# A change to a kernel

A Trainium2 kernel in Tile. Each change is traced through the code before it is run; then its result is given, and at the end why.

## The inputs

From the reference program:

~~~python
D_MODEL = 1024
BATCH = 1
SEQ = 1024
DEPTH = 1
DEC_BATCH = 1
DEC_SEQ = 32
PAST_LEN = 2048
CHUNK = 64
A_HEADS = 16
A_KV_HEADS = 2
A_HEAD_DIM = 64
A_GROUP = A_HEADS // A_KV_HEADS
WINDOW = 128
WIN_CHUNKS = WINDOW // CHUNK
A_Q_W = A_HEADS * A_HEAD_DIM
A_KV_W = A_KV_HEADS * A_HEAD_DIM
NUM_BUCKETS = 32
MAX_DISTANCE = 128
B_HEADS = 8
B_KEY_DIM = 128
B_VAL_DIM = D_MODEL // B_HEADS
B_KEY_W = B_HEADS * B_KEY_DIM
B_VAL_W = B_HEADS * B_VAL_DIM
D_FF = 2816
CONV_W = 3
PLE_DIM = 256
EPS = 1e-6
NEG_INF = -1e30
_SPLIT_SIZES = (A_Q_W, A_KV_W, A_KV_W, B_KEY_W, B_KEY_W, B_VAL_W, B_VAL_W, D_MODEL, D_MODEL)
IN_COLS = sum(_SPLIT_SIZES)
SPLIT_POINTS = tuple(int(s) for s in np.cumsum(_SPLIT_SIZES)[:-1])
kernel_name = "hybrid_swa_hgrn2_convffn_stream_step"
_drawn_inputs = setup_inputs
def setup_inputs(seed: int = 0) -> dict:
    key = jax.random.key(seed)
    ks = jax.random.split(key, 32)
    f32 = jnp.float32
    def nrm(k, shape, scale):
        return jax.random.normal(k, shape, f32) * scale
    def gain(k, shape):
        return 1.0 + 0.05 * jax.random.normal(k, shape, f32)
    w_cache = min(WINDOW, PAST_LEN)
    return {
        "x_prompt": nrm(ks[0], (BATCH, SEQ, D_MODEL), 1.0),
        "x_sample": nrm(ks[1], (DEC_BATCH, DEC_SEQ, D_MODEL), 1.0),
        "cache_win_k": nrm(ks[2], (DEPTH, DEC_BATCH, w_cache, A_KV_HEADS, A_HEAD_DIM), 1.0),
        "cache_win_v": nrm(ks[3], (DEPTH, DEC_BATCH, w_cache, A_KV_HEADS, A_HEAD_DIM), 1.0),
        "state_hgrn": nrm(ks[4], (DEPTH, DEC_BATCH, B_HEADS, B_KEY_DIM, B_VAL_DIM), 0.5),
        "cache_ffn_conv": nrm(ks[5], (DEPTH, DEC_BATCH, CONV_W - 1, D_FF), 1.0),
        "p_prompt": nrm(ks[6], (DEPTH, BATCH, SEQ, PLE_DIM), 1.0),
        "p_sample": nrm(ks[7], (DEPTH, DEC_BATCH, DEC_SEQ, PLE_DIM), 1.0),
        "rel_bias_table": nrm(ks[8], (NUM_BUCKETS, A_HEADS), 0.5),
        "lb_logits": nrm(ks[9], (DEPTH + 1, B_KEY_W), 0.5),
        "g_pre_mix": gain(ks[10], (DEPTH, D_MODEL)),
        "w_in": nrm(ks[11], (DEPTH, D_MODEL, IN_COLS), D_MODEL ** -0.5),
        "attn_sinks": nrm(ks[12], (DEPTH, A_HEADS), 0.5),
        "g_hgrn_out": gain(ks[13], (DEPTH, B_VAL_DIM)),
        "w_br_a": nrm(ks[14], (DEPTH, A_Q_W, D_MODEL), A_Q_W ** -0.5),
        "w_br_b": nrm(ks[15], (DEPTH, B_VAL_W, D_MODEL), B_VAL_W ** -0.5),
        "w_out": nrm(ks[16], (DEPTH, D_MODEL, D_MODEL), D_MODEL ** -0.5),
        "g_post_mix": gain(ks[17], (DEPTH, D_MODEL)),
        "g_pre_ffn": gain(ks[18], (DEPTH, D_MODEL)),
        "w_up": nrm(ks[19], (DEPTH, D_MODEL, 2 * D_FF), D_MODEL ** -0.5),
        "w_conv": nrm(ks[20], (DEPTH, CONV_W, D_FF), CONV_W ** -0.5),
        "b_conv": nrm(ks[21], (DEPTH, D_FF), 0.02),
        "w_down": nrm(ks[22], (DEPTH, D_FF, D_MODEL), D_FF ** -0.5),
        "g_post_ffn": gain(ks[23], (DEPTH, D_MODEL)),
        "w_ple": nrm(ks[24], (DEPTH, PLE_DIM, D_MODEL), PLE_DIM ** -0.5),
        "w_ple_gate": nrm(ks[25], (DEPTH, D_MODEL, D_MODEL), D_MODEL ** -0.5),
    }
def setup_inputs(seed=0):
    import zlib
    import numpy as np
    out = dict(_drawn_inputs(seed))
    spreads = {}
    factors = {'attn_sinks': 8.0, 'b_conv': 4.99}
    for name, (base, spread) in spreads.items():
        noise = np.random.default_rng([zlib.crc32(name.encode()), seed]).standard_normal(out[name].shape)
        drawn = base * np.exp(spread * noise) if base else spread * noise
        out[name] = __import__('jax').numpy.asarray(drawn.astype(out[name].dtype))
    for name, factor in factors.items():
        out[name] = (out[name] * factor).astype(out[name].dtype)
    return out
~~~

## The kernel

This version passes the check below. Parts that the changes do not touch are left out, as marked.

~~~python
from contextlib import ExitStack, contextmanager
import numpy as np
import concourse.bass as bass
import concourse.tile as tile
from concourse import mybir
from concourse.masks import make_identity
from concourse._compat import with_exitstack
F32 = mybir.dt.float32
F32R = mybir.dt.float32r
I32 = mybir.dt.int32
AF = mybir.ActivationFunctionType
ALU = mybir.AluOpType
AX = mybir.AxisListType
P = 128
D = 1024
KT = 8
# ... lines 17 to 20 left out
T = 1056
GR = ((0, 384), (384, 384), (768, 288))
GMAX = 384
SO = 256
H = 264
G4 = tuple((H * g, H) for g in range(4))
M3 = 352
G3 = tuple((M3 * g, M3) for g in range(3))
T88 = ((0, 88), (88, 88), (176, 88))
T96 = ((0, P), (P, P), (2 * P, 96))
RUNS = ((-255, 15), (-90, 14), (-63, 13), (-45, 12), (-31, 11), (-22, 10), (-15, 9), (-11, 8),
# ... lines 32 to 34 left out
def bucket_rows():
    rows = np.zeros((32, 384), np.float32)
    for n, (lo, b) in enumerate(RUNS):
        hi = RUNS[n + 1][0] if n + 1 < len(RUNS) else 129
        rows[b, lo + 255:hi + 255] = 1.0
# ... lines 40 to 45 left out
def layer_kernel(
# ... lines 47 to 49 left out
    g_post_mix, g_pre_ffn, w_up, w_conv, b_conv, w_down, g_post_ffn, w_ple, w_ple_gate, buckets,
    y_prompt, y_sample, o_pk, o_pv, o_pstate, o_pconv, o_sk, o_sv, o_sstate, o_sconv,
):
# ... lines 53 to 55 left out
    wp = ctx.enter_context(tc.tile_pool(name="wp", bufs=1, side="left"))
    lctx = ExitStack()
    lp = lctx.enter_context(tc.tile_pool(name="lp", bufs=1, side="left"))
    dp = ctx.enter_context(tc.tile_pool(name="dp", bufs=1, space=bass.MemoryType.DRAM))
    n_names = [0]
    def nm(s):
        n_names[0] += 1
        return f"{s}_{n_names[0]}"
    def right(name, bufs=1):
        return tc.tile_pool(name=name, bufs=bufs, side="right", reuse_waits="tile")
    dma, gdma = nc.sync.dma_start, nc.gpsimd.dma_start
    V, S, G, E = nc.vector, nc.scalar, nc.gpsimd, nc.tensor
    def behind(*engines):
        st = ExitStack()
        for e in engines:
            ins = next((i for i in reversed(nc.cur_bb.bb.instructions) if i.engine == e.engine), None)
            if ins is not None:
                st.enter_context(tc.issue_after(ins))
        return st
    @contextmanager
    def held(e):
        cur = nc.cur_bb.bb.instructions
        ins = next(i for i in reversed(cur) if i.engine == e.engine)
        n = len(cur)
        yield
        for i in nc.cur_bb.bb.instructions[n:]:
            tc.add_manual_dep(i, ins.name, mybir.DependencyInfo(
                mybir.DependencyClass.NoSync, mybir.DependencyReason.DATA), reason="held")
# ... lines 84 to 99 left out
    rb_d = dp.tile([16, 24, 384], F32, name="rb_d")
    ya_d = [dp.tile([P, T], F32, name=f"ya_d{i}") for i in range(8)]
    yb_d = [dp.tile([P, T], F32, name=f"yb_d{i}") for i in range(8)]
    ta_d = [dp.tile([P, T], F32, name=f"ta_d{i}") for i in range(8)]
    tb_d = [dp.tile([P, T], F32, name=f"tb_d{i}") for i in range(8)]
    mx_d = [dp.tile([P, T], F32, name=f"mx_d{i}") for i in range(8)]
    xt_d = dp.tile([P, 8, T], F32, name="xt_d")
    t_d = [dp.tile([P, 4, 384], F32, name=f"t_d{j}") for j in range(4)]
    x1_d = dp.tile([P, 8, T], F32, name="x1_d")
    ple_d = dp.tile([P, 8, T], F32, name="ple_d")
    pc_d = [dp.tile([P, 2, 2, H], F32, name=f"pc_d{g}") for g in range(4)]
# ... lines 111 to 116 stand in the diff
    ws_d = dp.tile([4, P, 11, P], F32, name="ws_d")
    def ltile(part, g):
        n = GR[g][1]
        ts = [lp.tile([P, 4, n], F32R, tag=f"{part}{g}{a}", name=nm(part)) for a in range(2)]
        return [ts[k // 4][:, k % 4, :] for k in range(8)]
    def rows_cols(src, r0, c, n, kt):
        return src[0, r0:r0 + kt * P, c:c + n].rearrange("(k p) c -> p k c", p=P), kt, n
    def in_cols(c):
        return rows_cols(w_in, 0, c, P, KT)
# ... lines 126 to 137 left out
    plan += [rows_cols(w_br_a, 0, c * P, P, KT) for c in range(8)]
    plan += [rows_cols(w_br_b, 0, c * P, P, KT) for c in range(8)]
    plan += [rows_cols(w_out, 0, c * P, P, KT) for c in (*range(8), *range(8))]
    n_mix = len(plan)
    plan += [rows_cols(w_ple_gate, 0, c * P, P, KT) for c in (4, 5, 0, 1, 2, 3, 6, 7)]
    limit = [n_first]
    raws, ready, used = [], [], [0]
    def load_raw(tag="wr"):
        src, kt, n = plan[len(raws)]
        raws.append(wp.tile([P, kt, n], F32, tag=tag, name=nm("wr"), bufs={"wr": 2, "wb": 8}[tag]))
        dma(raws[-1][:], src)
    def load_next(at=None, lo_later=False):
        _, kt, n = plan[len(ready)]
        if len(raws) == len(ready):
            load_raw()
        raw = raws[len(ready)]
        if at is None:
            hi = wp.tile([P, kt, n], F32R, tag="wb", name=nm("wh"), bufs=8)
            lo = wp.tile([P, kt, n], F32R, tag="wb", name=nm("wl"), bufs=8)
        else:
            hi, lo = at if isinstance(at, tuple) else (at[:, 0], at[:, 1])
        if hi_on[0] == "act":
            S.copy(hi[:], raw[:])
        else:
            V.tensor_copy(hi[:], raw[:])
        ready.append((hi, lo))
        def low():
            V.tensor_tensor(lo[:], raw[:], hi[:].bitcast(F32), op=ALU.subtract)
        return low if lo_later else low()
    hi_on = ["act"]
    def next_w(ahead=2):
        while len(ready) < min(limit[0], used[0] + 1 + ahead):
            load_next()
        used[0] += 1
        return ready[used[0] - 1]
    def product(ps, w, wsl, xh, xl, ks, first=True, last=True):
        for n, (kw, kx) in enumerate(ks):
# ... lines 175 to 180 left out
    KS = tuple((k, k) for k in range(KT))
    def rsqrt_steps(pool, out, v, n):
# ... lines 183 to 187 left out
        for _ in range(3):
# ... lines 189 to 195 left out
    def rsqrt(pool, out, v, n):
        for _ in rsqrt_steps(pool, out, v, n):
            pass
    def split(hi, lo, src, scale=None):
        if scale is None:
            S.copy(hi, src)
            V.tensor_tensor(lo, src, hi.bitcast(F32), op=ALU.subtract)
        else:
            S.mul(hi, src, scale)
            V.scalar_tensor_tensor(lo, src, scale, hi.bitcast(F32), op0=ALU.mult, op1=ALU.subtract)
# ... lines 206 to 217 left out
    def load_x(dst, g, n, src_p, src_s):
# ... lines 219 to 221 left out
        r0 = GR[g][0] + n * P
        dma(dst[:], src_p[0, r0:r0 + P, :])
        return P
    def stream(blocks, small):
        m = 0
        for get_w, g, out in blocks:
            n = GR[g][1]
# ... lines 229 to 249 left out
    def gate_out(dst, put=dma):
        def out(g, b):
            o, n = GR[g]
            t = gtile()
            S.activation(t[:, :n], b[:, :n], AF.Tanh, scale=0.5)
            put(dst[:, o:o + n], t[:, :n])
        return out
    def norm_rows(rs, tiles, out):
        n = sum(m_ for _, m_ in tiles)
# ... lines 259 to 266 left out
    with right("ap") as ap:
# ... lines 268 to 336 left out
        def q_out(i):
            def out(g, b):
# ... lines 339 to 345 left out
                V.scalar_tensor_tensor(qa[64:128, :n], b[0:64, :n], -0.125, qa[0:64, :n].bitcast(F32),
                                       op0=ALU.mult, op1=ALU.subtract)
                S.mul(qb[64:128, :n], b[64:128, :n], -0.125)
                V.scalar_tensor_tensor(qb[0:64, :n], b[64:128, :n], -0.125,
                                       qb[64:128, :n].bitcast(F32), op0=ALU.mult, op1=ALU.subtract)
# ... lines 351 to 370 left out
        def scores(i, j):
# ... lines 372 to 376 left out
            for h, q in enumerate(qs[i, g]):
# ... lines 378 to 396 left out
        def turn(i, j):
# ... lines 398 to 402 left out
            for a, (_, kc, kn) in enumerate(tl):
# ... lines 404 to 408 left out
            else:
                sl = [(kn, slice(a * 256, a * 256 + 2 * m_)) for a, (_, _, kn) in enumerate(tl)]
# ... lines 411 to 416 left out
        def values(i, js):
# ... lines 418 to 420 left out
            for x, j in enumerate(js):
# ... lines 422 to 424 left out
                for a, (vt_, _, kn) in enumerate(tl):
# ... lines 426 to 439 left out
        def h_sums(k):
# ... lines 441 to 444 left out
            V.tensor_tensor(b11, b11, b12, op=ALU.subtract)
            V.tensor_tensor(b12, b12, b22, op=ALU.subtract)
            V.tensor_tensor(b22, b22, b11, op=ALU.add)
            V.tensor_tensor(b21, b21, b22, op=ALU.subtract)
            for j, b in enumerate((b22, b12, b11, b21)):
                gdma(t_d[j][:, k, :], b)
        with tc.tile_pool(name="np", bufs=1, side="right", reuse_waits="tile") as np_:
            def load_tile(xt, g, n):
                if g == 2 and n < 2:
                    t = wp.tile([P, D], F32, tag="wr", name=nm("x"), bufs=2)
                else:
                    t = np_.tile([P, D], F32, tag="x", name=nm("x"), bufs=4)
                xt.append((t, load_x(t, g, n, x_prompt, x_sample)))
            def squares(ss, t, rows, n):
                sq = wp.tile([P, D], F32, tag="wb", name=nm("sq"), bufs=8)
                S.activation(sq[:rows], t[:rows], AF.Square, accum_out=ss[:rows, n:n + 1])
            def stat_group(g, xt, ss=None):
                rs = np_.tile([P, 3], F32, tag="rs", name=nm("rs"), bufs=3)
                if ss is None:
# ... lines 464 to 466 left out
                    for n, (t, rows) in enumerate(xt):
                        squares(ss, t, rows, n)
                V.tensor_scalar(ss[:], ss[:], 1.0 / D, EPS, op0=ALU.mult, op1=ALU.add)
                for _ in rsqrt_steps(np_, rs[:], ss[:], 3):
# ... lines 471 to 476 left out
            def x_cols(g, xt, k):
                n_ = GR[g][1]
                b = tr_bank()
                for n, (t, rows) in enumerate(xt):
                    E.transpose(b[:, n * P:n * P + rows], t[:rows, k * P:(k + 1) * P],
                                ident[:rows, :rows])
                if g == 1:
                    xc = np_.tile([P, GMAX], F32, tag="xc", name=nm("xc"), bufs=8)
                else:
                    if k == 0:
                        xgs.append(np_.tile([P, 3 * KT * P], F32, tag="xg", name="xg2"))
# ... lines 488 to 494 stand in the diff
                norm_rows(rs, row_tiles(g), rb[:, :GR[g][1]])
                return rb
            def h_part(g, k, rb, xc):
                n_ = GR[g][1]
                h = np_.tile([P, GMAX], F32, tag="h", name=nm("h"), bufs=2)
                o_, i_, r_ = h[:, :n_], xc[:, :n_] if g else xc[:], rb[:, :n_]
# ... lines 501 to 503 left out
                return lambda: split(La[g][k], Lb[g][k], h[:, :n_])
            def vector_rows():
# ... lines 506 to 508 left out
                for r, a, n in ((0, g_post_mix, 8), (8, g_pre_ffn, 8), (16, g_post_ffn, 8),
                                (24, lb_logits, 16)):
                    gdma(gv[r:r + n], a.rearrange("o (r p) -> (o r) p", p=P))
                gdma(gv[40:41], g_hgrn_out)
                cv = np_.tile([88, P], F32, name="cvrows")
                gdma(cv[0:66], w_conv[0].rearrange("j (r p) -> (j r) p", p=P))
                gdma(cv[66:88], b_conv.rearrange("o (r p) -> (o r) p", p=P))
                cr = np_.tile([44, P], F32, name="crows")
                gdma(cr[:], cache_ffn_conv[0, 0].rearrange("j (r p) -> (j r) p", p=P))
# ... lines 518 to 523 left out
            def derived():
# ... lines 525 to 528 left out
                V.tensor_tensor(e[:, 0, :], l0, m[:], op=ALU.subtract)
                V.tensor_tensor(e[:, 1, :], l1, m[:], op=ALU.subtract)
# ... lines 531 to 544 left out
                gdma(nsink[:], attn_sinks.to_broadcast([P, 16]))
                V.tensor_scalar(nsink[:], nsink[:], -1.0, None, op0=ALU.mult)
            def bias_rows():
                tb = np_.tile([32, 16], F32, name="tb")
                oh = gtile()[:32]
                gdma(tb[:], rel_bias_table)
                gdma(oh[:], buckets)
# ... lines 552 to 555 left out
            outs = (k_out, v_out, q_out(0))
            wz = np_.tile([P, 256], mybir.dt.bfloat16, name="wz")
            V.memset(wz[:], 0.0)
            def warm(n):
                b = o_bank()
                for _ in range(n):
                    with behind(E):
# ... lines 563 to 569 stand in the diff
                    b = (tr_bank, mm_bank, s_bank)[n]()
                    for k in range(4):
                        c = (4 * a + k) * P
                        with behind(E):
                            E.transpose(b[:, k * P:(k + 1) * P], t[:, c:c + P], ident[:])
                    copy = V.tensor_copy if e is V else S.copy
                    copy(xg[:, n, 4 * a:4 * a + 4, :], b[:].rearrange("p (k c) -> p k c", c=P))
            xt, rs, rb = ([], [], []), [], []
            for n in range(3):
                load_tile(xt[0], 0, n)
            rows = vector_rows()
            load_raw()
# ... lines 582 to 589 stand in the diff
                squares(ss, *xt[0][n], n)
                x_tile(n, (V, V) if n < 2 else (V, S))
            with behind(E):
                vectors(rows[:1])
            rs.append(stat_group(0, xt[0], ss))
            warm(16)
            with behind(V):
# ... lines 597 to 599 left out
            with behind(E):
                rb.append(rows_of(0, rs[0]))
            warm(12)
            xcs = [[xg[:, :, k, :] for k in range(KT)], [], []]
            banks = [[mm_bank() for _ in range(3)], [s_bank(), s_bank(), o_bank()]]
            LAG = (0, 2, 5)
            def step(u, g, k):
                product(banks[g][u][:, :GR[g][1]], ws[u], ALL, La[g], Lb[g], KS[k:k + 1], k == 0, k == KT - 1)
# ... lines 608 to 610 left out
            for m in range(3 * KT + 1):
                g, k = m // KT, m % KT
                if m < 3 * KT:
                    with behind(V) if m < KT else ExitStack():
                        parts = h_part(g, k, rb[g], xcs[g][k])
                    if 0 < m <= KT:
                        with behind(V):
                            late()
                    if m < KT:
# ... lines 620 to 622 left out
                    if g == 0:
                        if 1 < m < 5:
                            with behind(S):
                                squares(ss, *xt[1][m - 2], m - 2)
                        with behind(E, V, S):
                            while len(xcs[1]) < min(KT, 2 * (k - 2)):
                                xcs[1].append(x_cols(1, xt[1], len(xcs[1])))
                        if m > 4:
                            for _ in range(4):
                                with behind(V):
                                    next(chain, None)
                        if m == 7:
                            rb.append(rows_of(1, rs[1]))
                            while len(xcs[1]) < KT:
                                xcs[1].append(x_cols(1, xt[1], len(xcs[1])))
                    elif g == 1:
                        xcs[2].append(x_cols(2, xt[2], k))
                        if k == 1:
# ... lines 641 to 646 stand in the diff
                if m in (4, 5, 6):
                    with held(E):
                        dma(xt_d[:, :, (m - 4) * P:(m - 3) * P], xg[:, m - 4])
                if m == 2:
                    with behind(V):
                        lo_1()
                if m == 5:
                    with behind(V, S):
                        ws.append(next_w(0))
                if m == KT + 1:
                    vectors(rows[1:])
                    bias_rows()
                if m >= 1:
                    g, k = (m - 1) // KT, (m - 1) % KT
                    if g == 2 and k == 0:
                        banks.append([mm_bank() for _ in range(3)])
# ... lines 663 to 669 left out
                    if (g, k) == (0, KT - 1):
                        for u in (1, 2):
                            for k_ in range(KT - LAG[u], KT):
                                step(u, 0, k_)
                if m == KT + 3:
                    for b, out in zip(banks[0], outs):
                        out(0, b)
                if m == 2 * KT:
                    with behind(V), behind(G):
# ... lines 679 to 682 left out
        def pinned(f, *engines):
            with behind(*engines):
# ... lines 685 to 687 left out
        for i in range(8):
# ... lines 689 to 695 left out
            if i == 0:
                bias_load(0)
                for m, f in enumerate(v_rows + [cache_parts] + k_rows, 2):
# ... lines 699 to 704 left out
            for j in range(9):
                at = lo_ + (hi_ - lo_) * j // 9
                small.setdefault(at, []).append(lambda i=i, j=j: scores(i, j))
                small.setdefault(at + 3, []).append(lambda i=i, j=j: turn(i, j))
                if j % 2 or j == 8:
                    js = (8,) if j == 8 else (j - 1, j)
                    small.setdefault(at + 5, []).append(lambda i=i, js=js: values(i, js))
# ... lines 712 to 718 left out
        TH.append(tp.tile([P, 4, 384], F32R, tag=f"TH{j}", name=f"TH{j}"))
        TL.append(tp.tile([P, 4, 384], F32R, tag=f"TL{j}", name=f"TL{j}"))
        dma(TL[j][:].bitcast(F32), t_d[j][:])
    def t_split(j):
        for k in (0, 2):
            src = TL[j][:, k:k + 2, :].bitcast(F32)
            S.copy(TH[j][:, k:k + 2, :], src)
            V.tensor_tensor(TL[j][:, k:k + 2, :], src, TH[j][:, k:k + 2, :].bitcast(F32),
                            op=ALU.subtract)
# ... lines 728 to 740 left out
    SEQ = [tuple(range(8))] * (NB - 1) + [(0, 1, 4, 3, 6, 5, 2, 7)]
    raw_b, ready_b, gens_b, n_b = {}, [], {}, [0]
    def b_raw(u):
        raw_b[u] = []
        for c in BU[u]:
            t = wp.tile([P, KT, P], F32, tag="wb" if u % 2 else "wr", name=nm("wu"),
# ... lines 747 to 749 left out
    def b_parts(u):
        f1, f2 = raw_b.pop(u)
        ss = wp.tile([P, KT, P], F32, tag="wb", name=nm("sa"), bufs=8)
        s1, s3 = ss[:, 0:4, :], ss[:, 4:8, :]
        a11, a12, a21, a22 = f1[:, 0:4, :], f1[:, 4:8, :], f2[:, 0:4, :], f2[:, 4:8, :]
        def parts(src):
            t = wp.tile([P, 2, 4, P], F32R, tag="wb", name=nm("wt"), bufs=8)
            S.copy(t[:, 0], src)
            V.tensor_tensor(t[:, 1], src, t[:, 0].bitcast(F32), op=ALU.subtract)
            ready_b.append(t)
        parts(a11)
        V.tensor_tensor(s1, a21, a22, op=ALU.add)
        V.tensor_tensor(s3, a11, a21, op=ALU.add)
        V.tensor_tensor(a11, a11, s1, op=ALU.add)
        yield
        src = (None, a11, a12, s3, s1, a21, a22, a12)
# ... lines 766 to 793 left out
    with right("bp") as bp:
        def bt(tag, cols, bufs, dt=F32):
# ... lines 796 to 977 left out
        def tile_in(h, j):
# ... lines 979 to 983 left out
                d["S"] = bp.tile([P, P], F32, tag="S", name=nm("S"), bufs=3)
# ... lines 985 to 1004 left out
            new = bp.tile([P, P], F32, tag="S", name=nm("S"), bufs=3)
# ... lines 1006 to 1012 left out
            put = gdma if h == 7 else dma
# ... lines 1014 to 1043 left out
        def group_out(h, g):
            d = HD[h]
            o, n = GR[g]
# ... lines 1047 to 1052 left out
            (gdma if h == 7 else dma)(yb_d[h][:, o:o + n], sg[:, :n])
        NP = 22
        pieces, small = [], {}
        def at(m, f, *a):
            small.setdefault(m, []).append(lambda: f(*a))
        def t_split_late(j):
            with behind(S):
                t_split(j)
        for j, m in ((1, 0), (2, 2), (3, 3)):
            at(m, t_split_late, j)
        for h in range(8):
# ... lines 1064 to 1066 left out
            at(m0 + 11, decay, h)
            for g in range(3):
                at(m0 + 12 + 3 * g, factors, h, g)
            at(m0 + (14 if h else 16), k_turn, h, 0)
            at(m0 + (17 if h else 19), k_turn, h, 1)
            at(m1, v_turn, h, 0)
            at(m1 + 3, v_turn, h, 1)
            at(m1 + 6, k_turn, h, 2)
            at(m1 + 8, v_turn, h, 2)
            last = h == 7
            for j in range(9):
                t_in = m1 + 2 + (j if last else j * 3 // 2)
                at(t_in, tile_in, h, j)
                at(t_in + (1 if last else 2), tile_out, h, j)
            for g, m in enumerate((12, 13, 15) if last else (16, 18, 21)):
                at(m1 + m, group_out, h, g)
        def up_sums(u):
            a11, a12, a21, a22 = (rows_cols(w_up, 512 * r, c * DFF + u * P, P, 4)[0] for c in range(2) for r in range(2))
            for t, terms in zip(uw_d[u], ((a21, a22), (a11, a21), (a11, a21, a22), (a12, a11, a21, a22))):
                for n, src in enumerate(terms):
                    yield lambda t=t, src=src, n=n: gdma(t[:], src, **({"accum_op": ALU.add} if n else {}))
        def held_put(f):
            with held(E):
                f()
        for n, f in enumerate([*up_sums(1), *up_sums(2)]):
            at(24 + 6 * n, held_put, f)
        pieces += gate_unit(16, "La10") + gate_unit(17, "Lb10")
        at(len(pieces) - 14, load_raw)
        at(len(pieces) - 13, load_raw)
        for m, (run, ev) in enumerate(pieces[:-5]):
            run()
            if ev is not None:
# ... lines 1099 to 1110 left out
    def mt(tag, bufs):
        return mp.tile([P, H], F32, tag=tag, name=nm(tag), bufs=bufs)
    def load_split(src, hi, lo, g, k):
        o, n = G4[g]
        t = mt("ld", 14)
        dma(t[:], src[k][:, o:o + n])
        split(hi[g][k], lo[g][k], t[:])
    with right("mp") as mp:
# ... lines 1119 to 1124 left out
        for m, (run, ev) in enumerate(pieces[-5:]):
            run()
            if ev is not None:
                with behind(S):
# ... lines 1129 to 1135 left out
        lq = ctx.enter_context(
            tc.tile_pool(name="lq", bufs=1, side="left", reuse_waits="tile"))
        pt = ctx.enter_context(
            tc.tile_pool(name="pt", bufs=1, space=PSUM, reuse_waits="tile"))
        qctx = ExitStack()
        pq = qctx.enter_context(
            tc.tile_pool(name="pq", bufs=1, space=PSUM, reuse_waits="tile"))
# ... lines 1143 to 1152 left out
        for c in range(8):
            w = next_w(1 if c < 2 else 2)
            for g, (o, n) in enumerate(G4):
                ta = mt("ta", 4)
# ... lines 1157 to 1159 left out
                gdma(mx_d[c][:, o:o + n], ta[:])
                b_ = 4 * c + g
                for n_ in range(23 + 5 * b_, min(32, 28 + 5 * b_)) if b_ < 2 else ():
                    load_split(ya_d, Ra, Rb, n_ // 8, n_ % 8)
                if b_ in (1, 5):
                    with held(E):
                        load_raw()
                for n_ in range((b_ - 4) * 8 // 7, (b_ - 3) * 8 // 7) if b_ > 3 else ():
                    load_split(yb_d, Ya, Yb, n_ // 8, n_ % 8)
        Ra = [columns8(rp, 2 * g, "Ra") for g in range(4)]
        Rb = [columns8(rp, 2 * g + 1, "Rb") for g in range(4)]
        def p_cols(g):
# ... lines 1172 to 1177 left out
                dma(r[:n], p_prompt[0, 0, t0:t0 + n, :])
                if n < 88:
                    dma(r[n:88], p_sample[0, 0])
                for k in range(2):
                    E.transpose(bs[k][:, 88 * i:88 * i + 88], r[:88, k * P:(k + 1) * P],
                                ident[:88, :88])
# ... lines 1184 to 1189 stand in the diff
            w = next_w()
            for g, (o, n) in enumerate(G4):
                tb_ = mt("ta", 4)
                dma(tb_[:], tb_d[c][:, o:o + n])
                ma = mt("ma", 3)
                dma(ma[:], mx_d[c][:, o:o + n])
                b = block(w, ALL, Ya[g], Yb[g], KS, n)
# ... lines 1197 to 1202 stand in the diff
        rs = pool.tile([P, 3], F32, tag="nr", name=nm("nr"), bufs=2)
        V.memset(v[:], 1.0)
        for i, (c, m_) in enumerate(tiles):
            E.matmul(t[:m_, i:i + 1], sq[:, c:c + m_], ones[:], start=True, stop=True)
        for a, e_ in ((0, 2), (2, 3)):
            m_ = tiles[a][1]
# ... lines 1209 to 1213 left out
    where = (("l4", "l6", "l7", "r0", "r1", "r2", "l5"), ("r3", "r5", "r6", "l0", "l3", "l1", "r4"))
# ... lines 1215 to 1220 left out
    x1q = [[None, None] for _ in range(4)]
# ... lines 1222 to 1230 left out
    def x_load(g):
        if g > 1:
            t = page(lq, g - 2, [P, 8, H], "x")[:].bitcast(F32)
            x1q[g] = [t[:, 0:4, :], t[:, 4:8, :]]
            for i in range(2):
                gdma(x1q[g][i], xt_d[:, 4 * i:4 * i + 4, H * g:H * g + H])
            return
        for i in range(2):
            x1q[g][i] = oz.tile([P, 4, H], F32, tag="x4", name=nm("x4"), bufs=3)
            gdma(x1q[g][i][:], xt_d[:, 4 * i:4 * i + 4, H * g:H * g + H])
    def sums88(t, g, sq):
        for i in range(3):
            o = t[:88, 3 * (g % 2) + i:3 * (g % 2) + i + 1]
            for k, q in enumerate(sq):
                E.matmul(o, q[:, 88 * i:88 * i + 88], ones[:], start=k == 0, stop=k == len(sq) - 1)
    def pair_norm(p, scale, t=None, wait=False):
        sums = t is None
# ... lines 1248 to 1266 left out
        V.tensor_tensor(zz, zz, rb, op=ALU.mult)
        V.tensor_tensor(x[:], x[:], zz, op=ALU.add)
    def x1_scale(g, i):
        x = x1q[g][i]
        gdma(x1_d[:, 4 * i:4 * i + 4, H * g:H * g + H], x[:])
# ... lines 1272 to 1293 left out
    def build_ops(p):
        def at(j):
# ... lines 1296 to 1301 left out
        def part(j, src):
            t = at(j)
            S.copy(t[:, 0], src)
            V.tensor_tensor(t[:, 1], src, t[:, 0].bitcast(F32), op=ALU.subtract)
        part(0, b11)
        yield
        V.tensor_tensor(b11, b11, b12, op=ALU.subtract)
        V.tensor_tensor(b12, b12, b22, op=ALU.subtract)
        yield
        part(6, b22)
        V.tensor_tensor(b22, b22, b11, op=ALU.add)
# ... lines 1313 to 1315 left out
        V.tensor_tensor(b21, b21, b22, op=ALU.subtract)
# ... lines 1317 to 1325 left out
    def early_parts():
        raw = early(4, [P, 2, KT, P])
        for a, h in enumerate((0, DFF)):
            dma(raw[:, a], rows_cols(w_up, 0, h, P, KT)[0])
        yield
        f1, f2 = raw[:, 0], raw[:, 1]
# ... lines 1332 to 1334 left out
        def parts(src):
# ... lines 1336 to 1340 left out
            V.tensor_tensor(t[:, 1], src, t[:, 0].bitcast(F32), op=ALU.subtract)
            if n % 2 or n == 6:
                gdma(fw_d[n // 2][:, 0:n % 2 + 1], done[-1][:, 0:n % 2 + 1].bitcast(F32))
            done[0] += 1
        parts(a11)
        V.tensor_tensor(s1, a21, a22, op=ALU.add)
        yield
        V.tensor_tensor(a21, a11, a21, op=ALU.add)
        V.tensor_tensor(a11, a11, s1, op=ALU.add)
# ... lines 1350 to 1352 left out
        V.tensor_tensor(a12, a12, a11, op=ALU.add)
# ... lines 1354 to 1360 left out
        for c in range(2):
            raw = early(4 + c, [P, 2, 512])
# ... lines 1363 to 1369 left out
        t = [wp.tile([P, 2, 512], F32R, tag="wb", name=nm("wh"), bufs=8) for _ in range(2)]
# ... lines 1371 to 1391 left out
                t = wp.tile([P, KT, P], F32, tag="wr", name=nm("ple"), bufs=2)[:]
# ... lines 1393 to 1424 left out
            t = wp.tile([P, 2, 4, P], F32R, tag="wb", name=nm("wt"), bufs=8)
# ... lines 1426 to 1430 left out
            t1 = wp.tile([P, 2, 4, P], F32, tag="wb", name=nm("sa"), bufs=8)
# ... lines 1432 to 1442 left out
            s1 = wp.tile([P, 4, P], F32, tag="wb", name=nm("sa"), bufs=8)[:]
# ... lines 1444 to 1466 left out
                t = wp.tile([P, 2, 4, P], F32R, tag="wb", name=nm("wt"), bufs=8)
# ... lines 1468 to 1619 left out
    def up_unit(u):
# ... lines 1621 to 1676 left out
        for ps, steps in (((0,), order), ((1,), early)) if u == 0 else (((0, 1), order),):
            for n, (i, t, first, then) in enumerate(steps):
# ... lines 1679 to 1693 left out
                if ps == (1,) and n == 4:
                    with behind(E):
# ... lines 1696 to 1708 left out
    SETS = (("l4", "r3", "l6", "r5", "l7", "r6"), ("r0", "l0", "r1", "l3", "r2", "l1"))
    def page_at(s, shape, name):
        return page(lq if s[0] == "l" else rp, s[1:], shape, name)
    def to_parts(t, n, raw=None):
        src = t[:, 1, 0:n, :].bitcast(F32) if raw is None else raw
        S.copy(t[:, 0, 0:n, :], src)
        V.tensor_tensor(t[:, 1, 0:n, :], src, t[:, 0, 0:n, :].bitcast(F32), op=ALU.subtract)
    X = {}
    def x_in(i, q):
        j, p = divmod(q, 2)
        n = KC[j][1]
        t = X[i, p, j] = page_at(SETS[i % 2][q], [P, 2, 4, H], "X")
# ... lines 1721 to 1725 left out
    WS = ((A21,), (A11, A12, ALU.add), (A22,), (A11, A22, ALU.add),
          (A12, A22, ALU.subtract), (A21, A11, ALU.subtract), (A11,))
    NQ = 84
    W = {}
    def w_in_(q):
        i, c, j = q // 12, q // 3 % 4, q % 3
        k0, n = KC[j]
        tag = "wb" if q % 2 or i == 6 else "wr"
        raw = W[q] = wp.tile([P, 2, 4, P], F32, tag=tag, name=nm("wq"), bufs={"wb": 8, "wr": 2}[tag])
        if i == 0:
            dma(raw[:, 0, 0:n, :], ws_d[c][:, k0:k0 + n, :])
            return
        for a in range(len(WS[i]) // 2 + 1):
            r, h = WS[i][a]
            dma(raw[:, a, 0:n, :], dw[:, k0:k0 + n, r, h * 512 + c * P:h * 512 + c * P + P])
    def w_parts(q):
        i, n, raw = q // 12, KC[q % 3][1], W[q]
        t = W[q] = wp.tile([P, 2, 4, P], F32R, tag="wb", name=nm("wd"), bufs=8)
        src = raw[:, 0, 0:n, :]
        if len(WS[i]) > 1:
            with behind(V) if q < 3 else ExitStack():
                V.tensor_tensor(src, src, raw[:, 1, 0:n, :], op=WS[i][2])
        to_parts(t, n, src)
    def w_sum(k, a):
        dst = ws_d[:].rearrange("c p k e -> p k c e")[:, k]
        src = dw[:, k, (A21, A22)[a][0], (A21, A22)[a][1] * 512:(A21, A22)[a][1] * 512 + 512]
        src = src.rearrange("p (c e) -> p c e", e=P)
        with held(E):
            if a:
                gdma(dst, src, accum_op=ALU.add)
            else:
                gdma(dst, src)
# ... lines 1758 to 1771 left out
    def acc_page(s, name):
        return page_at(s, [P, 4, 2, H], name)[:].bitcast(F32)
# ... lines 1774 to 1806 left out
    def x2_norm(h):
# ... lines 1808 to 1810 left out
        with behind(V):
# ... lines 1812 to 1821 left out
    def x2_pages(h):
        s = SETS[1 - h]
        a = [page_at(s[n], [P, 4, 2, H], "x2") for n in range(4)]
        xh[h] = [a[k // 4][:, k % 4] for k in range(KT)]
        xl[h] = [a[2 + k // 4][:, k % 4] for k in range(KT)]
    def cols_of(t, k, h):
        return halves(t[:, k, :])[:, :, h, :]
    x1s = {}
    def x2_load(h, k):
        x1s[h, k] = ep.tile([P, 2, H], F32, tag="t", name=nm("x1"), bufs=4)
        dma(x1s[h, k][:], cols_of(x1_d, k, h))
    def x2_part(h, k):
        x1 = x1s.pop((h, k))
        ak = out_block(h, k)
# ... lines 1836 to 1849 stand in the diff
            x2_part(0, s - 3)
# ... lines 1851 to 1866 stand in the diff
            acc[key] = acc_page(s, "acc")
        for c in range(4):
            b = pf.tile([P, 2, 512], F32, tag="st", name=nm("st"), bufs=3)
            for j, (k0, n) in enumerate(KC):
                q, s = 12 * i + 3 * c + j, 3 * c + j
                if q == 2:
                    finish_up()
# ... lines 1874 to 1877 left out
                if i < 6 and a <= s < a + 6:
                    with held(E) if i == 0 else ExitStack():
# ... lines 1880 to 1887 left out
                        x_parts(i_, t - a)
                w = W.pop(q)
                for p in range(2):
                    x = X[i, p, j]
                    for k in range(n):
                        o = b[:, p, 0:H]
                        first, last = j == 0 and k == 0, j == 2 and k == n - 1
# ... lines 1895 to 1901 stand in the diff
                        x2_rows(0)
                if i == 6:
                    last_product(s)
            d_out(i, c, b[:, :, 0:H])
            if i == 2:
                square(0, 4 + c)
            elif i == 4:
# ... lines 1909 to 1918 left out
    def y_start(h, c):
        y = ep.tile([P, 2, H], F32, tag="t", name=nm("y"), bufs=4)
        pl = ep.tile([P, 2, H], F32, tag="pl", name=nm("pl"), bufs=2)
        with held(E):
# ... lines 1923 to 1926 left out
        S.activation(y, b, AF.Tanh, scale=0.5)
        V.scalar_tensor_tensor(y, y, 1.0, pl, op0=ALU.add, op1=ALU.mult)
        V.scalar_tensor_tensor(y, y, 0.5, a, op0=ALU.mult, op1=ALU.add)
# ... lines 1930 to 1938 left out
    def y_store(h, i0, m, fc):
        for a, b, t in y_spans(h):
            a_, b_ = max(a, i0), min(b, i0 + m)
            if a_ < b_:
                t += a_ - a
                dst = y_prompt[0, t:t + b_ - a_, fc] if t < 1024 else y_sample[0, t - 1024:t - 1024 + b_ - a_, fc]
                yield a_ - i0, b_ - i0, dst
    def y_done(h, c, y):
        fc = slice((c - 1) * P, (c + 1) * P)
        col = (c % 2) * P
        if h == 0 or c < 6:
            if c % 2 == 0:
                yrs[0] = ep.tile([P, 4, 256], F32, tag="yr", name=nm("yr"), bufs=3)
# ... lines 1952 to 1956 left out
            S.copy(yrs[0][:, :, col:col + P], t[:, :].rearrange("p (a b) -> p a b", b=P))
# ... lines 1958 to 1960 left out
            if c % 2:
                o = H * h
                dma(y_prompt[0, o:o + 256, fc].rearrange("(a p) c -> p a c", p=P), yrs[0][:, 0:2, :])
                for n in (2, 3):
                    for a, b, dst in y_store(h, P * n, P, fc):
                        dma(dst, yrs[0][a:b, n, :])
            return
        for p in range(2):
            if c % 2 == 0:
                yrs[p] = ep.tile([P, 4, 256], F32, tag="yr", name=nm("yr"), bufs=3)
            yr = yrs[p]
            t = tr_bank()
            for n in range(3):
                E.transpose(t[:88, n * P:(n + 1) * P], y[:, p, 88 * n:88 * n + 88], ident[:])
            o = H * (2 * p + h)
            f = 2 if o + H > 1024 else 3
            if (h, c, p) == (1, 7, 1):
                for n in range(2):
                    S.copy(yr[:88, n, col:col + P], t[:88, n * P:(n + 1) * P])
                    dma(y_prompt[0, o + 88 * n:o + 88 * n + 88, fc], yr[:88, n, :])
                S.copy(yr[:88, 2, col:col + P], t[:88, 2 * P:3 * P])
                S.dma_start(y_prompt[0, o + 176:1024, fc], yr[:56, 2, :])
                dma(y_sample[0, :, fc], yr[56:88, 2, :])
                continue
            S.copy(yr[:88, 0:3, col:col + P], t[:88, :3 * P].rearrange("p (a b) -> p a b", b=P))
            if c % 2:
                dma(y_prompt[0, o:o + 88 * f, fc].rearrange("(a p) c -> p a c", p=88), yr[:88, 0:f, :])
                if f < 3:
                    dma(y_prompt[0, o + 176:1024, fc], yr[:56, 2, :])
                    dma(y_sample[0, :, fc], yr[56:88, 2, :])
    WHOLE = (slice(None), slice(None), slice(None))
    g0 = len(ready) - 4
    gate_at = {c: g0 + n for n, c in enumerate((4, 5, 0, 1, 2, 3, 6, 7))}
    for h in range(2):
        for c in range(8):
            if h == 0:
                if c == 0:
                    gate_next()
                    load_raw()
                    gate_next()
                    load_raw()
                    x2_pages(1)
                if c in (2, 3):
                    gate_next(SETS[0][2 + c])
            wh, wl = ready[gate_at[c]]
# ... lines 2006 to 2008 left out
            for p in range(2):
                for k in range(KT):
# ... lines 2011 to 2013 left out
                    E.matmul(o, wl[:, k, :], a, start=False, stop=k == KT - 1)
# ... lines 2015 to 2020 left out
            if h == 0:
# ... lines 2022 to 2025 left out
                if c == 2:
                    with behind(E):
# ... lines 2028 to 2038 left out
_INS = ['x_prompt', 'x_sample', 'cache_win_k', 'cache_win_v', 'state_hgrn', 'cache_ffn_conv',
        'p_prompt', 'p_sample', 'rel_bias_table', 'lb_logits', 'g_pre_mix', 'w_in', 'attn_sinks',
        'g_hgrn_out', 'w_br_a', 'w_br_b', 'w_out', 'g_post_mix', 'g_pre_ffn', 'w_up', 'w_conv',
        'b_conv', 'w_down', 'g_post_ffn', 'w_ple', 'w_ple_gate']
# ... lines 2043 to 2045 left out
def build(shapes):
# ... lines 2047 to 2049 left out
    for i, shape in enumerate(_OUTS):
        args.append(nc.dram_tensor(f"out_{i}_dram", shape, F32, kind="ExternalOutput").ap())
# ... lines 2052 to 2054 left out
def kernel(**inputs):
# ... lines 2056 to 2060 left out
    return tuple(r.results[0][f"out_{i}_dram"] for i in range(len(_OUTS)))
~~~

## The check

Each version is built for the chip and then run in the instruction-level simulator with its race detector on. The run must end, and the outputs must be finite and agree with the reference within bounds. A version can fail by a data race, a semaphore race, a deadlock, NaN or inf, wrong values, a read of memory that it has not written, or a refusal by the build. The simulator fills memory that was never written with NaN and refuses most reads of bytes that still belong to an earlier tile. Tile gives a tile its slot at its first write; tiles of one tag take their slots in the order in which the code first writes them, while other ready work may be reordered; a deadlock over slots is found when the kernel is built. The race detector takes semaphore waits and drains, with what follows from them, as order. Queue order serves between TensorE's matmuls and transposes, except in the row-tile case below; on another engine it does not order a compute instruction's write after an earlier compute instruction's read, whatever the distance. It also counts as data races, when nothing orders them, two engines on one PSUM bank and 32-partition quadrant, reads included; two matmuls from different row tiles of one tiling mode into one bank and quadrant; and two Pool instructions in which different Q7 cores both read or both write the same 16 partitions, the cores being counted from each operand's start partition. A wait on an engine's compute instruction covers its earlier compute instructions. Most reads of SBUF or PSUM bytes last written under another tensor's name are refused, padding included.

## Change 1, to the kernel above

~~~diff
--- before.py
+++ after.py
@@ -111,6 +111,7 @@
     KC = ((0, 4), (4, 4), (8, 3))
     td = [[dp.tile([P, 2, 4, H], F32, name=f"td{i}_{j}") for j in range(3)] for i in range(7)]
     fw_d = [dp.tile([P, 2, 2, 4, P], F32, name=f"fw_d{i}") for i in range(4)]
+    gw_d = [dp.tile([P, 2, KT, P], F32, name=f"gw_d{i}") for i in range(4)]
     uw_d = {u: [dp.tile([P, 4, P], F32, name=f"uw_d{u}_{i}") for i in range(4)] for u in (1, 2)}
     pw_d = [dp.tile([P, 2, 2, 512], F32, name=f"pw_d{i}") for i in range(2)]
     dw = w_down[0].rearrange("(m r p) c -> p m r c", r=2, p=P)
@@ -488,7 +489,11 @@
                     xc = xgs[0][:, k * GMAX:(k + 1) * GMAX]
                 copy = V.tensor_copy if k % 4 == 3 else S.copy
                 copy(xc[:, :n_], b[:, :n_])
-                dma(xt_d[:, k, GR[g][0]:GR[g][0] + n_], xc[:, :n_])
+                put = (xt_d[:, k, GR[g][0]:GR[g][0] + n_], xc[:, :n_])
+                if g == 1:
+                    puts.append(put)
+                else:
+                    dma(*put)
                 return xc
             def rows_of(g, rs):
                 rb = np_.tile([P, GMAX], F32, tag="rb", name=nm("rb"), bufs=2)
@@ -563,7 +568,7 @@
                         E.matmul(b[:, 0:256], wz[:, 0:P], wz[:], start=True, stop=True)
             xg = np_.tile([P, 3 * KT * P], F32, tag="xg", name="xg")
             xg = xg[:].rearrange("p (n k c) -> p n k c", n=3, k=KT)
-            xgs = []
+            xgs, puts = [], []
             def x_tile(n, engines):
                 t = xt[0][n][0]
                 for a, e in enumerate(engines):
@@ -582,8 +587,9 @@
             load_raw()
             for n in range(2):
                 load_tile(xt[1], 1, n)
-            load_raw("wb")
             load_tile(xt[1], 1, 2)
+            with behind(nc.sync):
+                load_raw("wb")
             ss = np_.tile([P, 3], F32, tag="ss", name=nm("ss"), bufs=3)
             warm(9)
             for n in range(3):
@@ -641,6 +647,8 @@
                             rs.append(stat_group(2, xt[2]))
                         if k == 6:
                             rb.append(rows_of(2, rs[2]))
+                        with held(E):
+                            gdma(*puts[k])
                 if m == 3:
                     for n in range(3):
                         load_tile(xt[2], 2, n)
@@ -1184,6 +1192,16 @@
             for k in range(2):
                 split(pc[:, 0, k, :], pc[:, 1, k, :], bs[k][:, :H])
             dma(pc_d[g][:], pc[:].bitcast(F32))
+        def gate_part(q):
+            t, k = q // 4, 2 * (q % 4)
+            c = (4, 5, 0, 1)[t]
+            raw, hi, lo = (mt("ld", 14)[:, 0:2 * P] for _ in range(3))
+            r3 = raw.rearrange("p (k c) -> p k c", c=P)
+            dma(r3, rows_cols(w_ple_gate, k * P, c * P, P, 2)[0])
+            S.copy(hi.bitcast(F32R), raw)
+            V.tensor_tensor(lo.bitcast(F32R), raw, hi, op=ALU.subtract)
+            for a, src in enumerate((hi, lo)):
+                gdma(gw_d[t][:, a, k:k + 2, :], src.rearrange("p (k c) -> p k c", c=P))
         for c in range(8):
             if c % 2:
                 p_cols(c // 2)
@@ -1197,6 +1215,9 @@
                 V.scalar_tensor_tensor(tb_[:], tb_[:], 1.0, b[:, :n], op0=ALU.add, op1=ALU.mult)
                 V.tensor_tensor(tb_[:], tb_[:], ma[:], op=ALU.add)
                 split(Ra[g][c], Rb[g][c], tb_[:])
+                if g % 2:
+                    with behind(V):
+                        gate_part(2 * c + g // 2)
     def norm_sums(pool, sq, tiles, scale):
         t = tr_bank()
         v = pool.tile([P, 3], F32, tag="nv", name=nm("nv"), bufs=2)
@@ -1836,14 +1857,23 @@
         V.scalar_tensor_tensor(ak, ak, g_pffn[:, k:k + 1], rbs[h][:], op0=ALU.mult, op1=ALU.mult)
         V.tensor_tensor(ak, ak, x1[:], op=ALU.add)
         split(xh[h][k], xl[h][k], ak)
+    def gate_load(t, at=None):
+        raws.append(None)
+        if at is None:
+            w = [wp.tile([P, KT, P], F32R, tag="wb", name=nm("gw"), bufs=8)[:] for _ in range(2)]
+            for a in range(2):
+                dma(w[a].bitcast(F32), gw_d[t][:, a])
+        else:
+            w = page_at(at, [P, 2, KT, P], "gw")
+            dma(w[:].bitcast(F32), gw_d[t][:])
+            w = [w[:, a] for a in range(2)]
+        ready.append(tuple(w))
     def gate_next(at=None):
         load_next(None if at is None else page_at(at, [P, 2, KT, P], "gw"))
     def last_product(s):
         if s == 0:
             x2_pages(0)
             limit[0] = len(plan)
-            load_raw()
-            load_raw()
             for k in range(2):
                 x2_load(0, k)
         if 3 <= s < 11:
@@ -1851,16 +1881,14 @@
             if s < 9:
                 x2_load(0, s - 1)
         if s == 3:
-            gate_next(SETS[1][4])
+            gate_load(0, SETS[1][4])
+        if s == 5:
+            gate_load(1, SETS[1][5])
+        if s == 8:
+            gate_load(2)
+        if s == 10:
+            gate_load(3)
             load_raw()
-        if s == 5:
-            gate_next(SETS[1][5])
-            load_raw()
-        if s == 8:
-            gate_next()
-            load_raw()
-        if s == 10:
-            gate_next()
             load_raw()
     for i in range(7):
         for s, key in ACC_AT.get(i, ()):
@@ -1895,7 +1923,7 @@
                         E.matmul(o, w[:, 0, k, :], x[:, 0, k, :], start=first, stop=False)
                         E.matmul(o, w[:, 0, k, :], x[:, 1, k, :], start=False, stop=False)
                         E.matmul(o, w[:, 1, k, :], x[:, 0, k, :], start=False, stop=last)
-                if i == 5 and s == 4:
+                if i == 5 and s == 7:
                     x2_norm(0)
                 if (i, s) == (6, 0):
                     with behind(E):
~~~

### Trace

1. Hunks in order.
- H1: four DRAM tiles `gw_d`, [128, 2, 8, 128] fp32.
- H2: `x_cols` queues the `xt_d` store of group 1 in `puts`; tag "xc", bufs=8.
- H3: `puts` declared.
- H4: `load_raw("wb")` moves behind `load_tile(xt[1], 1, 2)` on the sync queue; tags "wb", "x".
- H5: `gdma(*puts[k])` under `held(E)` in the `g == 1` trips.
- H6: `gate_part(q)`: three "ld" tiles (bufs 14), a `w_ple_gate` load, a split, two stores to `gw_d`.
- H7: `gate_part(2 * c + g // 2)` at odd g.
- H8: `gate_load`; two `load_raw()` calls leave `s == 0`.
- H9: four `gate_next` calls become `gate_load(0..3)`; two `load_raw()` calls at s == 10; tags "wb", "wr", pages SETS[1][4], SETS[1][5].
- H10: `x2_norm(0)` moves from (i, s) = (5, 4) to (5, 7).

2. H2, H3, H5. Is `puts` full before it is read? At m == 7, `while len(xcs[1]) < KT` finds the eight calls of `x_cols(1, ...)` already complete, so `puts` holds k = 0..7. The reads come at m = 8..15, with k = m % 8 = 0..7. Each store covers `xt_d[:, k, 384:768]` from `xc[:, :384]`, the bytes that `copy(xc[:, :n_], b[:, :n_])` wrote.
Does the later release starve the tag? Eight tiles meet `bufs=8`, and group 2 uses tag "xg", so no ninth "xc" tile asks for a slot.
`x_load` reads `xt_d` far later in program order, so the write is still traced before its reader. Both sides are fp32, a plain copy on the Pool queue.

3. H5, the held edge. `held(E)` ties the store to the last TensorE instruction traced, which lies in `x_cols(2, ...)` or `rows_of(2, ...)` of the same trip. The edge points backwards. A cycle needs that TensorE instruction to depend on the release of an "xc" slot, and step 2 finds no such request. Among the Pool neighbours, the `bias_rows` loads at m = 9 touch `tb` and `oh`, not `xc`.

4. H4. Slots of "x" (bufs=4): three tiles of group 0 and `xt[1][0]` fill them; `xt[1][1]` and `xt[1][2]` wait for group 0 tiles 0 and 1 to be released. The raw load now stands behind these. Does that release need the raw tile? Tile 0 and 1 are read by `squares` and the transposes of `x_tile`. `squares` needs a "wb" slot for `sq`, and "wb" tiles are first written in code order, raw before `sq`. So the chain to test is: `sq` after raw, raw after the load of `xt[1][2]`, that load after the release of `xt[0][1]`, that release after `squares(ss, *xt[0][1], 1)`, which writes `sq`.

5. The cycle of step 4 examined. `load_tile(xt[1], 1, 2)` is the sixth "x" tile: it needs two releases. `squares` reads `t[:rows]` of `xt[0][n]`, so every group 0 release needs an `sq` write under `tag="wb"`. `xt[1][0]` is not released either until its own `squares` at m = 2, also "wb". So no "x" slot frees before an `sq` tile is first written.
In the old order the raw "wb" load followed the load of `xt[1][1]`, which also waits for a slot, but no edge tied the two, and the ready raw load could be scheduled first. The new code has `with behind(nc.sync): load_raw("wb")`, and `behind` enters `tc.issue_after(ins)` on the last sync instruction, the DMA into `xt[1][2]`. The raw DMA runs on the same engine, so it receives the edge.
The raw tile is the first "wb" tile written in the printed code; `sq` tiles come after it in code. With tiles of one tag first written in code order:
- raw "wb" write waits for the DMA of `xt[1][2]` (new edge);
- that DMA waits for an "x" slot;
- the slot waits for `S.activation(sq[:rows], t[:rows], AF.Square, ...)`;
- that activation is the first write of a later "wb" tile and waits for the raw write.
One condition remains: all three group 0 tiles use "x". `if g == 2 and n < 2` sends only group 2 to "wr", so they do. `load_x` lines 219 to 221 are left out; the printed `dma(dst[:], src_p[...])` is the sync DMA for full tiles, and group 1 tile 2 (rows 640..767) is one. The four links close on themselves, whatever the timing.

6. H6, H7 indices. q = 2c + g//2 runs 0..15: c=0, g=1 gives q=0, t=0, k=0, column block 4; c=0, g=3 gives q=1, k=2; c=3, g=3 gives q=7, t=1, k=6, block 5; c=7, g=3 gives q=15, t=3, k=6, block 1. Each `gw_d[t]` gets k = 0, 2, 4, 6 by two rows for both a, so it is fully written. The slice 0:256 fits H = 264. The source is rows k*128..(k+2)*128, shape [128, 2, 128], equal to `r3`.
`hi` is written through an F32R view and read as fp32; `lo = raw - hi`, the arithmetic of `load_next`. The stores are fp32 to fp32. Both VectorE inputs start at partition 0. Three "ld" tiles live at once against 14 slots, each released by its own readers.

7. H8, H9 bookkeeping. Let N = n_mix = len(raws) = len(ready) at s == 0. Each `gate_load` appends to both lists, giving N+4. The two `load_raw()` calls take `plan[N+4]` and `plan[N+5]`, blocks 2 and 3, into the two "wr" slots. `g0 = len(ready) - 4` = N maps blocks 4, 5, 0, 1 to t = 0..3, matching `(4, 5, 0, 1)[t]`. At h=0, c=0 `gate_next()` reads `raws[N+4]`, then `load_raw()` takes N+6; the second pair reads N+5 and loads N+7. The old code reached the same state there.
`w_in_` uses "wb" throughout i == 6, so "wr" is free. "wb" demand is two tiles each at s = 8 and 10, as before. The DMA destination is `.bitcast(F32)`, so no cast falls on the sync queue. The matmuls then read DMA-written bytes as F32R; whether the builder checks the producer of such an operand is not decided by printed lines, and the Trainium skill does not say. The removed splits carry only their own waits.

8. H10. `x2_norm(0)` still precedes `x2_rows(0)` at (6, 0), and the squares at i == 2 and 4 precede it. Its body is left out, lines 1808 to 1821.

9. Weighing. Steps 2, 3, 6 and 7 close on their indices and slot counts. Step 5 leaves a cycle between the "x" slots, the write order of tag "wb" and the new `issue_after` edge. It does not depend on timing, and a deadlock over slots is found at build, ahead of any simulated access. The uncertainty is whether the tag order binds the raw tile before `sq` as strictly as stated; lines 597 to 599 come after the squares and cannot break the chain. The forecast is a deadlock found when the kernel is built.

Verdict before the run: it deadlocks (chance of passing: 30 in 100).

### Result

The version deadlocked.

~~~text
DeadlockException: Deadlock detected!
Tile x_19_232 (needed by I-233, InstDMACopy from kernel.py::224) is waiting for a slot of tag 'x' of pool 'np' (bufs=4); all of that tag's slots are held by x_13_207, x_14_209, x_15_211, x_18_230.
Tile x_63_396 (needed by I-397, InstDMACopy from kernel.py::224) is waiting for a slot of tag 'wr' of pool 'wp' (bufs=2); all of that tag's slots are held by wr_16_226, wr_17_228.
If the tiles on a line above must be live at the same time, raise bufs= for their tag or give some of them another tag.
  line 2087, in kernel: nc = build([(n, a.shape) for n, a in named.items()])
  line 2080, in build: with tile.TileContext(nc) as tc:
~~~

## Trying a fix

Step 5 of the trace found this: x_19_232 is the tile of `xt[1][1]`, and the holders x_13 to x_15 and x_18 await their `sq`. x_63_396 waiting on "wr" follows. The repair must trace the group 0 `sq` tiles before the raw tile, keeping its `issue_after` edge.

~~~diff
--- before.py
+++ after.py
@@ -589,6 +589,4 @@
                 load_tile(xt[1], 1, n)
             load_tile(xt[1], 1, 2)
-            with behind(nc.sync):
-                load_raw("wb")
             ss = np_.tile([P, 3], F32, tag="ss", name=nm("ss"), bufs=3)
             warm(9)
@@ -596,4 +594,6 @@
                 squares(ss, *xt[0][n], n)
                 x_tile(n, (V, V) if n < 2 else (V, S))
+            with behind(nc.sync):
+                load_raw("wb")
             with behind(E):
                 vectors(rows[:1])
~~~

The three `sq` tiles now precede the raw tile in tag "wb", so group 0 squares and transposes can release "x" slots, both waiting loads proceed, and the raw load follows them. The same tiles share the eight "wb" slots, and the third raw is still traced before its use at m == 5. The left-out lines and the untested later hunks, the moved `x2_norm(0)` among them, could still hold a fault; passing is likelier than not. Chance of passing: 77 in 100.

The patched version passed the check.

The run confirms the cure: the order of first writes in tag "wb" no longer closes on the "x" slots, though the patched version was not run on a chip. "Must" is too strong: the edge set `behind` the load of `xt[1][0]`, which has a free slot, would also break the chain. The patch gives up the raw load's first place in "wb". That m == 5 is the third use rests on left-out lines.

## Why change 1 failed

The deciding rule is the check's: tiles of one tag are first written in the order in which the code writes them, so an edge on the first of them holds back all the later ones. The message names the slot waits alone; the "wb" link and the `issue_after` edge are read from the code. Before the change the same four "x" slots served, but the raw load had no edge and could go first.

On a chip. The build stops while the instructions are being ordered, so no program exists and nothing reaches a chip.

The trace in hindsight. Step 5 decided it and holds. The passing run bears out step 9's reading that the tag order binds the raw tile before `sq`: with the edge kept and the raw tile traced after the `sq` tiles, the build goes through. The patched version keeps `gate_load` and passes, so step 7's doubt is settled only for its operands, written by DMA from the DRAM tiles `gw_d`: the build and the simulator accept them. Step 5 rested partly on the left-out lines of `load_x`, step 7 on the left-out caller of `w_in_` for the "wr" slots, step 8 on the left-out body of `x2_norm`. The trace did not foresee the "wr" wait and named no second fault; the run showed none.

To carry over. When a change pins an instruction behind a load that must wait for a pool slot, check whether the pinned instruction is the first write of a tile whose tag the slot's releasing readers also write later in code. If so, list the waits and see whether they close into a cycle.
